# A change to a kernel

A Trainium2 kernel in raw Bass. Each change is traced through the code before it is run; then its result is given, and at the end why.

## The inputs

From the reference program:

~~~python
D_MODEL = 1024
BATCH = 1
SEQ = 512
DEPTH = 1
DEC_BATCH = 8
DEC_SEQ = 1
PAST_LEN = 4096
PAGE_SIZE = 128
HEAD_DIM = 64
ATTN_SCALE = HEAD_DIM ** -0.5
N_HEADS_A = 8
WIDTH_A = N_HEADS_A * HEAD_DIM
SB_BIAS_HI = -5.0
SB_BIAS_LO = -8.0
DILATED_GROUPS = ((128, 1), (512, 4), (2048, 16))
N_GROUPS_B = len(DILATED_GROUPS)
HEADS_PER_GROUP_B = 4
N_HEADS_B = N_GROUPS_B * HEADS_PER_GROUP_B
WIDTH_B = N_HEADS_B * HEAD_DIM
WIDTH_B_OUT = HEADS_PER_GROUP_B * HEAD_DIM
IN_WIDTH = 3 * WIDTH_A + 3 * WIDTH_B + 2 * D_MODEL
Q_BLOCK = 128
N_EXPERT_GROUPS = 4
EXPERTS_PER_GROUP = 8
N_EXPERTS = N_EXPERT_GROUPS * EXPERTS_PER_GROUP
D_EXPERT = 512
TOP_K_INNER = 2
RMS_EPS = 1e-6
kernel_name = "hybrid_stickbreak_dilated_hmoe_step"
~~~

The reference program's inputs, by name, type and shape:

~~~text
x_prompt: float32 [1, 512, 1024]
x_sample: float32 [8, 1, 1024]
cache_k_a: float32 [1, 320, 128, 8, 64]
cache_v_a: float32 [1, 320, 128, 8, 64]
page_table: int32 [8, 32]
cache_kv_b0: float32 [1, 8, 128, 2, 4, 64]
cache_kv_b1: float32 [1, 8, 512, 2, 4, 64]
cache_kv_b2: float32 [1, 8, 2048, 2, 4, 64]
g_attn: float32 [1, 1024]
w_in: float32 [1, 1024, 5888]
b_sb: float32 [1, 8]
w_br_a: float32 [1, 512, 1024]
w_br_b: float32 [1, 256, 1024]
w_o: float32 [1, 1024, 1024]
g_ffn: float32 [1, 1024]
w_group: float32 [1, 1024, 4]
b_group: float32 [1, 4]
w_expert: float32 [1, 1024, 32]
b_expert: float32 [1, 32]
w_gate_e: float32 [1, 32, 1024, 512]
w_up_e: float32 [1, 32, 1024, 512]
w_down_e: float32 [1, 32, 512, 1024]
g_final: float32 [1024]
~~~

## The kernel

This version passes the check below. Parts that the changes do not touch are left out, as marked.

~~~python
from contextlib import ExitStack
import numpy as np
import concourse.bass as bass
from concourse import mybir
F32 = mybir.dt.float32
F32R = mybir.dt.float32r
I32 = mybir.dt.int32
U32 = mybir.dt.uint32
ALU = mybir.AluOpType
ACT = mybir.ActivationFunctionType
AX = mybir.AxisListType.X
P = 128
D = 1024
KC = D // P
SEQ = 512
NB = SEQ // P
DEC = 8
TOK = SEQ + DEC
HD = 64
HA = 8
WA = HA * HD
SLOTS_B = 4
GROUPS = ((128, 1), (512, 4), (2048, 16))
NG = len(GROUPS)
HB = NG * SLOTS_B
WB = HB * HD
WBO = SLOTS_B * HD
# ... lines 28 to 33 left out
TILES = (3 * WA + 3 * WB) // P
GATE_TILES = 2 * D // P
QK_TILES = 2 * (WA + WB) // P
# ... lines 37 to 39 left out
EXPERTS = 32
E_GROUPS = 4
E_PER = EXPERTS // E_GROUPS
FF = 512
FC = FF // P
# ... lines 45 to 51 stand in the diff
OPEN = 1
NBLK = NB + 1
SLOPES = [[2.0 ** (-8.0 * (g * SLOTS_B + s + 1) / HB) for s in range(SLOTS_B)] for g in range(NG)]
def constants():
    p = np.arange(P)[:, None]
# ... lines 57 to 60 left out
    parts = {
        "ident": (p == f),
        "later_eq": (p >= f),
        "before": (p < f),
# ... lines 65 to 68 left out
        "ones": np.ones((P, P)),
        "own_head": (np.arange(WA)[None, :] // HD == p % HA),
        "iota": np.broadcast_to(np.arange(SLOT)[None, :], (P, SLOT)),
        "steps": np.broadcast_to(SLOT * (np.arange(TOK // SLOT)[None, :] + 1), (P, TOK // SLOT)),
        "pair0": (2 * t + 1) * (t < TOK),
        "pair1": (2 * t + 2) * (t < TOK),
        "token": (t + 1) * (t < TOK),
        "real": (t < TOK),
# ... lines 77 to 81 left out
        "row_bias": np.concatenate([-np.array(SLOPES[g])[None, :] * d * (P - p)
                                    for g, (_, d) in enumerate(GROUPS)], axis=1),
        "own_slot": (np.arange(WBO)[None, :] // HD == p % SLOTS_B),
# ... lines 85 to 95 left out
class Chain:
    def __init__(self, eng, sem):
        self.eng, self.sem, self.base, self.k = eng, sem, 0, 0
    def __call__(self, ins):
        self.k += 1
        ins.then_inc(self.sem, 1)
        self.eng.wait_ge(self.sem, self.base + self.k)
    def enter(self, i, per):
        self.before = self.base + self.k
        self.base, self.k = self.before + i * per, 0
    def leave(self, per, trips):
        assert self.k == per, (self.k, per)
        self.base, self.k = self.before + per * trips, 0
class Kernel:
    def __init__(self, nc, ctx, io, at):
        self.nc, self.ctx, self.io, self.at, self.sems = nc, ctx, io, at, []
    def sb(self, name, shape, dt=F32, ctx=None):
        return (ctx or self.ctx).enter_context(self.nc.sbuf_tensor(name, shape, dt))
    def ps(self, name, shape, ctx):
        return ctx.enter_context(self.nc.psum_tensor(name, shape, F32))
    def sem(self, name, ctx):
        sem = ctx.enter_context(self.nc.semaphore(name))
        self.sems.append(sem)
        return sem
    def pool_sem(self, name):
        return self.ctx.enter_context(self.nc.semaphore(name))
# ... lines 122 to 124 left out
    def const(self, name, rows=P):
        a, b = self.at[name]
        first, second = self.at["rel"][0], self.at["row_bias"][0]
        if b <= first:
            return self.consts[0:rows, a:b]
        if b <= second:
            return self.tables_b[0:rows, a - first:b - first]
        return self.tables_d[0:rows, a - second:b - second]
# ... lines 133 to 150 left out
def shift_pieces():
    out = []
    for g, (wlen, _) in enumerate(GROUPS):
# ... lines 154 to 158 left out
def shift(k, eng, pieces):
    for g, at, n in pieces:
        r = SHIFT_RUN if n % SHIFT_RUN == 0 else n
        v = lambda ap: ap.rearrange("b (n r) e -> n b (r e)", r=r)
        eng.dma_start(v(k.io[f"o_kvs{g}"][:, at:at + n, :]),
# ... lines 164 to 171 left out
def wa_of(k):
    return k.qk[:, 0:2 * WA // P, :].rearrange("p c n -> p (c n)")[:, 0:WA // P * D].rearrange("p (c n) -> p c n", n=D)
def wb_of(k):
    return k.scores[:].rearrange("p b h n -> p (b h n)").rearrange("p (c n) -> p c n", n=D)
def gate_of(k, a, b):
    flat = k.ring[:].rearrange("p s n -> p (s n)")
    at = (RING - GATES_FIRST) * ROWS_K * WA if b <= EARLY_TILES else -EARLY_TILES * 2 * TOK
    return flat[:, at + a * 2 * TOK:at + b * 2 * TOK].rearrange("p (c k n) -> p c k n", k=2, n=TOK)
def load_gates(k, sp, part):
    for what in range(2):
        a, b = ((0, EARLY_TILES), (EARLY_TILES, KC))[part]
        sp.dma_start(gate_of(k, a, b)[:, :, what], k.io["gates"].rearrange("p (k c) n -> p k c n", k=2)[:, what, a:b])\
            .then_inc(k.gates_in[part], 16)
def kv_b(k, b, g):
    i = b % (DEC // 2) * NG + g
    return k.qk[:, 2 * WA // P + 2 * (i // 2) + b // (DEC // 2), i % 2 * WBO:(i % 2 + 1) * WBO]
def load_samples_b(k, eng, what, samples, sem):
    for b in samples:
        for g, (_, d) in enumerate(GROUPS):
            eng.dma_start(kv_b(k, b, g), k.io[f"cache_kv_b{g}"][0, b].rearrange(
                "(n d) k h e -> n d k (h e)", d=d)[:, 0, what, :]).then_inc(sem, 16)
def prepare(k):
    nc = k.nc
    with ExitStack() as ctx:
        x = k.v_rows[:].rearrange("p b n -> p (b n)").rearrange("p (b n) -> p b n", n=D)
        junk = k.oT[:].rearrange("p c n -> p (c n)")[:, 0:D]
# ... lines 198 to 213 left out
        with nc.Block() as block:
# ... lines 215 to 242 left out
            def _(dve):
# ... lines 244 to 251 left out
                for b in range(NBLK):
                    r = rows_of(b)
                    dve.wait_ge(turned, b + 1)
                    dve.tensor_tensor(k.hT[:, :, b * P:b * P + r], tr[:, b % 2, :, 0:r],
                                      k.g_attn[:].unsqueeze(2).to_broadcast([P, KC, r]),
# ... lines 257 to 259 left out
                link(dve.tensor_tensor(page_f[:], page_f[:], k.const("page_of").unsqueeze(1).to_broadcast(
# ... lines 261 to 276 left out
def project(k):
    nc = k.nc
    H = TOK // 2
    N = TILES + GATE_TILES
    A = DEC * HA
    HEADS = (("q", 0, 4), ("k", 4, 8), ("v", 8, 12), ("q", 12, 18), ("k", 18, 24), ("v", 24, 30), ("gate", 30, N))
    kind = [what for what, a, b in HEADS for _ in range(a, b)]
    qk_at = {t: n for n, t in enumerate(t for t in range(N) if kind[t] in "qk")}
    with ExitStack() as ctx:
        w, w_in = k.w, k.w_in
        stage = k.sb("stage", [P, 2, TOK], ctx=ctx)
        krows = k.oT[:].rearrange("p c n -> p (c n)")[:, 0:NB * WB].rearrange("p (b n) -> p b n", b=NB)
        qrep = k.sb("q_rep", [P, DEC, WA], ctx=ctx)
# ... lines 290 to 292 left out
        rp = k.ps("rep_ps", [P, 512], ctx)
        flat = qrep[:].rearrange("p b n -> p (b n)")
        wt, run = flat[:, 0:A * PAGES], flat[:, A * PAGES:].rearrange("p (a r) -> p a r", r=ROWS_K)
        flat = k.oT[:].rearrange("p c n -> p (c n)")
# ... lines 297 to 307 left out
        def rows_at(t):
            if kind[t] == "k":
                return krows[:, :, (t - 4 if t < 8 else t - 18) * P:][:, :, 0:P]
            return k.v_rows[:, :, (t - 8 if t < 12 else t - 24 + WA // P) * P:][:, :, 0:P]
        def tile_of(t):
            return k.qk[:, qk_at[t], :] if t in qk_at else stage[:, t % 2, :]
        with nc.Block() as block:
            @block.sync
            def _(sp):
# ... lines 317 to 319 left out
                for m in range(2, N // 2):
# ... lines 321 to 324 left out
                    if m == 6:
                        sp.wait_ge(s["laid"], 8)
                        sp.dma_start(io["o_ka"].rearrange("(b p) n -> p b n", p=P), krows[:, :, 0:WA])\
                            .then_inc(k_out, 16)
                    if m == 8:
                        sp.wait_ge(s["laid"], 12)
                        sp.dma_start(io["o_va"].rearrange("(b p) n -> p b n", p=P), k.v_rows[:, :, 0:WA])\
                            .then_inc(v_out, 16)
                    if m == 14:
                        sp.wait_ge(s["laid"], 24)
                        for g in range(NG):
                            keep = min(GROUPS[g][0], SEQ) // P
                            sp.dma_start(io[f"o_kvp{g}"][:, 0:WBO].rearrange("(b p) n -> p b n", p=P),
                                         krows[:, NB - keep:NB, g * WBO:(g + 1) * WBO]).then_inc(k_out, 16)
                    if m == 17:
                        sp.wait_ge(s["laid"], 30)
                        for g in range(NG):
                            keep = min(GROUPS[g][0], SEQ) // P
                            sp.dma_start(io[f"o_kvp{g}"][:, WBO:2 * WBO].rearrange("(b p) n -> p b n", p=P),
                                         k.v_rows[:, NB - keep:NB, WA + g * WBO:WA + (g + 1) * WBO])\
                                .then_inc(v_out, 16)
                        sp.dma_start(io["o_kas"], k.samp[0:DEC, WA:2 * WA]).then_inc(k_out, 16)
                        sp.dma_start(io["o_vas"], k.samp[0:DEC, 2 * WA:3 * WA]).then_inc(v_out, 16)
                        for g, (wlen, _) in enumerate(GROUPS):
                            for c, sem in ((0, k_out), (1, v_out)):
                                at = 3 * WA + (1 + c) * WB + g * WBO
                                sp.dma_start(io[f"o_kvs{g}"][:, wlen - 1, c * WBO:(c + 1) * WBO],
                                             k.samp[0:DEC, at:at + WBO]).then_inc(sem, 16)
# ... lines 353 to 361 left out
            def _(pe):
                def turn(t):
# ... lines 364 to 370 left out
                    pe.transpose(ts[0:DEC, 0:P], tile_of(t)[:, SEQ:TOK],
                                 k.const("ident")).then_inc(s["turned"], 1)
                def later_keys():
                    pe.wait_ge(s["rep_laid"], DEC)
                    pe.wait_ge(s["totals"], 1)
                    pe.matmul(rp[:], k.const("later"), run[:, :, ROWS_K - 1], start=True, stop=False)
                    pe.matmul(rp[:], k.const("ones"), rest.rearrange("p a g -> p (a g)"), start=False,
                              stop=True).then_inc(s["later"], 1)
                for t in range(N):
# ... lines 380 to 386 left out
                    for half in range(2):
                        for c in range(KC):
                            last = pe.matmul(pp[:, j, half, 0:H], w[:, m % 2, c, j * P:(j + 1) * P],
                                             k.hT[:, c, half * H:(half + 1) * H], start=(c == 0), stop=(c == KC - 1))
# ... lines 391 to 393 left out
                    if 4 <= t < 4 + DEC:
# ... lines 395 to 399 left out
                        pe.matmul(rp[:], k.const("ident", DEC)[:, b:b + 1].to_broadcast([DEC, P]),
                                  k.samp[0:DEC, 0:WA], start=True, stop=True).then_inc(s["rep"], 1)
            @block.scalar
            def _(act):
                def keep(t):
# ... lines 405 to 412 left out
                    if kind[t] == "gate":
                        act.wait_ge(s["kept"], t + 1)
                        act.dma_start(io["gates"][:, t - TILES, :], stage[:, t % 2, :]).then_inc(gate_out[t % 2], 16)
# ... lines 416 to 423 left out
                for t in range(N):
# ... lines 425 to 427 left out
                    if 4 <= t < 4 + DEC:
                        b = t - 4
                        act.wait_ge(s["rep"], b + 1)
                        act.activation(qrep[:, b, :], rp[:], ACT.Copy).then_inc(s["rep_laid"], 1)
                    if t == N - 5:
# ... lines 433 to 435 left out
                        act.activation(wt, wt, ACT.Ln, bias=k.const("ones")[:, 0:1]).then_inc(s["logged"], 1)
# ... lines 437 to 488 left out
def attend(k):
# ... lines 490 to 515 left out
    with ExitStack() as ctx:
# ... lines 517 to 545 left out
        def used_all(eng, b):
            n = N_GROUPS + b * GROUPS_K + GROUPS_K - 1
            eng.wait_ge(k.ring_used[n % RING], n // RING + 1)
        with nc.Block() as block:
# ... lines 550 to 573 left out
            def _(pe):
# ... lines 575 to 623 left out
                def score_b(n, g):
# ... lines 625 to 628 left out
                    for i in range(2):
                        slot = 2 * j + i
# ... lines 631 to 645 left out
                def mix(n, lot):
                    if n < 0 or lot >= len(lots(n)):
                        return
                    j, qb = PAIRS[n]
                    if lot == 0:
                        if n + 2 < HA:
                            pe.wait_ge(s["z_kept"], n + 3)
                        else:
                            pe.wait_ge(s["less"], HA)
                        if n:
                            pe.wait_ge(s["y_kept"], n)
                    pe.wait_ge(s["laid"], lots_before[n] + lot + 1)
                    bl = blocks_of(qb)
                    for c, blk in enumerate(lots(n)[lot]):
                        g, kb = bl[blk]
                        for i in range(2):
                            at = WA + g * WBO + (2 * j + i) * HD
                            last = pe.matmul(mp[i * HD:(i + 1) * HD, :], k.v_rows[:, kb, at:at + HD],
                                             pt[:, (lots_before[n] + lot) % PT, c, i, :], start=(blk == 0),
                                             stop=(blk == len(bl) - 1))
                    last.then_inc(s["mixed"], 1)
# ... lines 667 to 715 left out
            def _(dve):
                def first(h):
# ... lines 718 to 728 left out
                        last = dve.tensor_tensor(soft[:, d], soft[:, d], k.const("before"), ALU.mult)
# ... lines 730 to 795 left out
            def _(act):
# ... lines 797 to 801 left out
                def softplus(h):
# ... lines 803 to 805 left out
                    act.activation(soft[:], soft[:], ACT.Ln, bias=k.const("ones")[:, 0:1]).then_inc(s["logged"], 1)
# ... lines 807 to 809 left out
                def keep_out(i):
                    act.wait_ge(s["o_made"], i + 1)
                    act.activation(k.oT[:, i, 0:SEQ], op[:], ACT.Copy).then_inc(s["o_kept"], 1)
                def keep_columns(b):
                    act.wait_ge(s["col_made"], b + 1)
                    act.activation(k.oT[:, 0:WA // P, SEQ + b], vp[:, 0:WA // P], ACT.Copy).then_inc(s["col_kept"], 1)
# ... lines 816 to 832 left out
                def keep_y(n):
                    j, qb = PAIRS[n]
                    act.wait_ge(s["mixed"], lots_before[n + 1])
                    act.activation(k.oT[:, WA // P + j, qb * P:(qb + 1) * P], mp, ACT.Copy).then_inc(s["y_kept"], 1)
# ... lines 837 to 864 left out
def merge(k):
    nc = k.nc
    BS = DEC * SLOTS_B
# ... lines 868 to 872 left out
    with ExitStack() as ctx:
# ... lines 874 to 900 left out
        ps = k.ps("mg_ps", [P, 8, 512], ctx)
# ... lines 902 to 908 left out
        with nc.Block() as block:
# ... lines 910 to 930 left out
            def _(pe):
                def replicate(b):
                    if b:
                        pe.wait_ge(s["rep_used"], b)
                    for c in range(2):
                        last = pe.matmul(ps[:, 6 + c, 0:HW], k.const("ident", DEC)[:, b:b + 1].to_broadcast([DEC, P]),
                                         k.samp[0:DEC, Q0 + c * HW:Q0 + (c + 1) * HW], start=True, stop=True)
                    last.then_inc(s["rep"], 1)
                def tile(t):
# ... lines 940 to 942 left out
                    for h in range(2):
                        for c in range(CA):
                            last = pe.matmul(ps[:, 2 * (t % 2) + h, 0:H], wa[:, c, n:n + P],
                                             k.oT[:, c, h * H:(h + 1) * H], start=(c == 0), stop=(c == CA - 1))
# ... lines 947 to 951 left out
                    for c in range(CB):
                        last = pe.matmul(ps[:, 4 + t % 2, :], wb[:, c, n:n + P], k.oT[:, CA + c, 0:SEQ],
# ... lines 954 to 983 left out
                def score_rows():
# ... lines 985 to 988 left out
                    for g in range(NG):
                        last = pe.matmul(ps[0:BS, 7, g:g + 1], dn[:, g].rearrange("p b s -> p (b s)"),
                                         k.const("ones", DEC)[:, 0:1], start=True, stop=True)
# ... lines 992 to 1000 left out
                def values():
                    pe.wait_ge(s["laid"], 1)
                    pe.wait_ge(s["values_in"], 16 * DEC * NG)
                    for g in range(NG):
                        pe.matmul(ps[0:BS, 6, 0:WBO], pn[:, g, :], k.samp[0:DEC, V0 + g * WBO:V0 + (g + 1) * WBO],
                                  start=(g == 0), stop=False)
                    for b0 in range(0, DEC, 4):
                        for g in range(NG):
                            for q in range(4):
                                last = pe.matmul(ps[q * BS:(q + 1) * BS, 6, 0:WBO], alone[:, b0 + q, g, :],
# ... lines 1011 to 1019 left out
                def samples_b():
                    pe.wait_ge(s["cols_kept"], 1)
                    for t in range(KC):
                        for c in range(CB):
                            last = pe.matmul(ps[:, 5, t * DEC:(t + 1) * DEC], wb[:, c, t * P:(t + 1) * P],
                                             k.oT[:, CA + c, SEQ:TOK], start=(c == 0), stop=(c == CB - 1))
# ... lines 1026 to 1062 left out
            def _(act):
# ... lines 1064 to 1073 left out
                def place(b):
                    r = rows_of(b)
                    act.wait_ge(s["h_turned"], b + 1)
                    act.activation(hT[:, :, b * P:b * P + r], ps[:, 2:4, :].rearrange("p a (c n) -> p (a c) n", n=P)[
                        :, :, 0:r], ACT.Copy).then_inc(s["placed"], 1)
# ... lines 1079 to 1085 left out
                place(0)
                place(1)
                norm(2)
                act.wait_ge(s["cols"], 1)
                act.activation(k.oT[:, CA:CA + CB, SEQ:TOK], ps[:, 7, 0:CB * DEC].rearrange("p (c b) -> p c b", b=DEC),
                               ACT.Copy).then_inc(s["cols_kept"], 1)
                place(2)
                norm(3)
                norm(4)
                place(3)
                place(4)
            @block.vector
            def _(dve):
                link = Chain(dve, own)
                def mix(t):
                    if t in (0, EARLY_TILES):
                        dve.wait_ge(k.gates_in[t // EARLY_TILES], 32)
                    dve.wait_ge(s["ya"], t + 1)
                    at = 2 * (t % 2)
                    dve.tensor_tensor(mixT[:, t, :].rearrange("p (h n) -> p h n", h=2),
                                      gate(t)[:, 0, :].rearrange("p (h n) -> p h n", h=2), ps[:, at:at + 2, 0:H],
                                      ALU.mult).then_inc(s["part_a"], 1)
                    dve.wait_ge(s["yb"], t + 1)
                    if t:
                        dve.wait_ge(s["mixed"], t)
                    dve.tensor_tensor(part, gate(t)[:, 1, 0:SEQ], ps[:, 4 + t % 2, :], ALU.mult)\
                        .then_inc(s["part_b"], 1)
                    dve.wait_ge(s["part_a"], t + 1)
                    dve.wait_ge(s["part_b"], t + 1)
                    dve.tensor_tensor(mixT[:, t, 0:SEQ], mixT[:, t, 0:SEQ], part, ALU.add).then_inc(s["mixed"], 1)
                def scores(b):
# ... lines 1117 to 1119 left out
                    for g in range(NG):
                        for c in range(2):
                            lo, hi = max(g * WBO, c * HW), min((g + 1) * WBO, (c + 1) * HW)
                            if lo < hi:
                                last = dve.tensor_tensor(prod[:, lo:hi], kv_b(k, b, g)[:, lo - g * WBO:hi - g * WBO],
# ... lines 1125 to 1146 left out
                link(dve.tensor_tensor(prod[0:DEC, :], k.samp[0:DEC, Q0:Q0 + WB], k.samp[0:DEC, K0:K0 + WB], ALU.mult))
                link(dve.tensor_reduce(sn[:].rearrange("p g s -> p (g s)"),
                                       prod[0:DEC, :].rearrange("p (n d) -> p n d", d=HD), axis=AX, op=ALU.add))
                for g in range(NG):
                    link(dve.tensor_tensor(dn[:, g], sn[:, g].unsqueeze(1).to_broadcast([DEC, DEC, SLOTS_B]),
                                           k.const("ident", DEC)[:, 0:DEC].unsqueeze(2).to_broadcast(
                                               [DEC, DEC, SLOTS_B]), ALU.mult))
                for t in range(KC):
                    if t >= 2:
                        scores(t - 2)
                    mix(t)
                for a, e in ((0, EARLY_TILES), (EARLY_TILES, KC)):
                    link(dve.tensor_copy(gate_s[:, a:e], gate_of(k, a, e)[:, :, 1, SEQ:TOK]))
# ... lines 1160 to 1165 left out
                for g in range(NG):
                    last = dve.scalar_tensor_tensor(
                        sc[:, g], sc[:, g], SCALE,
                        k.const("row_bias")[:, g * SLOTS_B:(g + 1) * SLOTS_B].unsqueeze(1).to_broadcast(
# ... lines 1170 to 1176 left out
                link(dve.tensor_scalar(pr[:, :, P:P + 1], ps[0:BS, 7, 0:NG].unsqueeze(2), SCALE, None, ALU.mult))
# ... lines 1178 to 1183 left out
                dve.tensor_tensor(xs[:], pr[:, :, P:P + 1].to_broadcast([BS, NG, DEC]),
                                  k.const("own_sample", BS).unsqueeze(1).to_broadcast([BS, NG, DEC]),
# ... lines 1186 to 1191 left out
                wide = [P, DEC, NG, BS]
                dve.tensor_tensor(alone[:], pt[:].unsqueeze(1).to_broadcast(wide),
                                  k.const("one_sample").rearrange("p (b n) -> p b n", b=DEC).unsqueeze(2)
                                  .to_broadcast(wide), ALU.mult).then_inc(s["laid"], 1)
                add(4)
                dve.wait_ge(s["values"], 1)
                dve.tensor_tensor(om[:], ps[:, 6, 0:WBO], k.const("own_slot"), ALU.mult).then_inc(s["own_kept"], 1)
# ... lines 1199 to 1204 left out
                dve.tensor_tensor(mixT[:, :, SEQ:TOK], mixT[:, :, SEQ:TOK], gate_s[:], ALU.add)\
# ... lines 1206 to 1213 left out
def route(k):
    nc = k.nc
    NR = E_GROUPS + EXPERTS
    MUL = TOK // SLOT
    BIG = 64.0
    done = k.done_semaphores()
    with ExitStack() as ctx:
# ... lines 1221 to 1235 left out
        both = small("both", EXPERTS)
        rank = small("rank", EXPERTS)
        tmp = small("tmp", EXPERTS)
        col = {n: small("col_" + n, 1) for n in ("rank", "full", "pos", "eid", "base", "slot", "some")}
        at_pos = [small(f"at_pos{n}", SLOT) for n in range(2)]
        at_slot = [small(f"at_slot{n}", 2 * ALL_SLOTS) for n in range(2)]
        cmp_ = k.sb("rt_cmp", [P, EXPERTS, MUL], ctx=ctx)
        more = k.sb("rt_more", [P, EXPERTS], ctx=ctx)
        upto = k.sb("rt_upto", [P, EXPERTS], ctx=ctx)
        base = k.sb("rt_base", [P, EXPERTS], ctx=ctx)
        which = k.sb("rt_which", [1, MORE, EXPERTS], ctx=ctx)
# ... lines 1247 to 1253 stand in the diff
            "tables", "slots")}
        own = k.sem("rt_dve", ctx)
# ... lines 1256 to 1265 stand in the diff
                    pool.sem_clear(sem)
            @block.scalar
            def _(act):
                act.wait_ge(s["chosen"], 1)
                act.activation(eg[:], shifted[:], ACT.Exp).then_inc(s["exped"], 1)
                act.wait_ge(s["chosen"], 2)
                act.activation(e2[:], e2[:], ACT.Exp).then_inc(s["exped"], 1)
            @block.tensor
# ... lines 1274 to 1289 stand in the diff
                        n += 1
                last.then_inc(s["tables"], 1)
            @block.vector
            def _(dve):
                link = Chain(dve, own)
                tt = lambda o, a, b, op: link(dve.tensor_tensor(o, a, b, op))
                wide = lambda ap, n: ap.to_broadcast([P, NBLK, n])
                real = k.const("real").unsqueeze(2)
                iota = lambda n: k.const("iota")[:, 0:n].unsqueeze(1).to_broadcast([P, NBLK, n])
                def first_largest(vals, n, most, onehot):
                    link(dve.tensor_reduce(most[:], vals, axis=AX, op=ALU.max))
                    tt(pick[:, :, 0:n], vals, wide(most[:], n), ALU.is_equal)
                    link(dve.scalar_tensor_tensor(pick[:, :, 0:n], pick[:, :, 0:n], -BIG, iota(n), ALU.mult, ALU.add))
                    link(dve.tensor_reduce(low[:], pick[:, :, 0:n], axis=AX, op=ALU.min))
                    tt(onehot[:], pick[:, :, 0:n], wide(low[:], n), ALU.is_equal)
                first_largest(lg[:, :, 0:E_GROUPS], E_GROUPS, mx[0], oh_g)
                dve.tensor_tensor(shifted[:], lg[:, :, 0:E_GROUPS], wide(mx[0][:], E_GROUPS), ALU.subtract)\
                    .then_inc(s["chosen"], 1)
                flat = [P, NBLK, E_GROUPS, E_PER]
                tt(by_g[:], lg[:, :, E_GROUPS:NR].rearrange("p b (g e) -> p b g e", g=E_GROUPS),
                   oh_g[:].unsqueeze(3).to_broadcast(flat), ALU.mult)
# ... lines 1311 to 1315 left out
                for q in range(2):
                    tt(one[q][:], oh_g[:].unsqueeze(3).to_broadcast(flat),
                       oh_k[q][:].unsqueeze(2).to_broadcast(flat), ALU.mult)
                    f = one[q][:].rearrange("p b g e -> p b (g e)")
                    tt(f, f, wide(real, EXPERTS), ALU.mult)
                oh = [o[:].rearrange("p b g e -> p b (g e)") for o in one]
                dve.tensor_tensor(both[:], oh[0], oh[1], ALU.add).then_inc(s["chosen"], 1)
                dve.wait_ge(s["exped"], 2)
                link(dve.tensor_reduce(pg[:], eg[:], axis=AX, op=ALU.add))
                link(dve.reciprocal(pg[:], pg[:]))
                link(dve.tensor_scalar(col["some"][:], e2[:], 1.0, None, ALU.add))
                link(dve.reciprocal(col["some"][:], col["some"][:]))
                tt(k.gate[:, :, 0:1], pg[:], col["some"][:], ALU.mult)
                tt(k.gate[:, :, 1:2], k.gate[:, :, 0:1], e2[:], ALU.mult)
# ... lines 1330 to 1336 stand in the diff
                tt(base[:], upto[:], more[:], ALU.subtract)
                tt(which[:], upto[0:1, :].unsqueeze(1).to_broadcast([1, MORE, EXPERTS]),
                   k.const("iota", 1)[:, 0:MORE].unsqueeze(2).to_broadcast([1, MORE, EXPERTS]), ALU.is_le)
                link(dve.tensor_reduce(eid[:], which[:], axis=AX, op=ALU.add))
                link(dve.tensor_scalar(k.owner[:], eid[:], float(EXPERTS - 1), None, ALU.min))
                link(dve.tensor_copy(k.n_more[:], upto[0:1, EXPERTS - 1:EXPERTS]))
                for q in range(2):
                    def total(out, table):
                        tt(tmp[:], oh[q], table, ALU.mult)
# ... lines 1346 to 1348 left out
                    total(c["eid"], iota(EXPERTS))
                    total(c["base"], base[:].unsqueeze(1).to_broadcast([P, NBLK, EXPERTS]))
                    tt(pick[:], wide(c["rank"][:], MUL), steps.unsqueeze(1).to_broadcast([P, NBLK, MUL]), ALU.is_ge)
# ... lines 1352 to 1355 left out
                    tt(c["slot"][:], c["base"][:], c["full"][:], ALU.add)
                    tt(c["slot"][:], c["slot"][:], c["eid"][:], ALU.subtract)
                    link(dve.tensor_scalar(c["slot"][:], c["slot"][:], float(EXPERTS - 1), None, ALU.add))
                    tt(c["slot"][:], c["slot"][:], c["some"][:], ALU.mult)
                    tt(c["slot"][:], c["slot"][:], c["eid"][:], ALU.add)
                    tt(at_pos[q][:], iota(SLOT), wide(c["pos"][:], SLOT), ALU.is_equal)
                    sl = at_slot[q][:, :, 0:ALL_SLOTS]
# ... lines 1363 to 1370 stand in the diff
                link(dve.tensor_scalar(empty[:], v, 0.0, float(NONE), ALU.is_equal, ALU.mult))
                for n in range(2):
                    part = slice(n * ALL_SLOTS, (n + 1) * ALL_SLOTS)
                    link(dve.scalar_tensor_tensor(k.index[:, n, 0:ALL_SLOTS], v[:, part], -1.0, empty[:, part],
                                                  ALU.add, ALU.add))
def load_half(k, sp, slot, q, e):
    name, c = (("w_gate_e", KC), ("w_up_e", KC), ("w_down_e", FC))[q // 2]
# ... lines 1378 to 1384 stand in the diff
        raw, raw_in = k.raw, k.raw_in
        xg = k.sb("ex_xg", [SLOT, 2, D], ctx=ctx)
        xT = k.sb("ex_xT", [P, KC, SLOT], ctx=ctx)
        sg = k.sb("ex_sg", [SLOT, FF], ctx=ctx)
        hm = k.sb("ex_hm", [SLOT, FF], ctx=ctx)
# ... lines 1390 to 1398 left out
        x_in = [k.pool_sem(f"ex_x_in{j}") for j in range(2)]
        y_out = [k.pool_sem(f"ex_y_out{j}") for j in range(2)]
        from_laid = [k.sem(f"ex_from_laid{j}", ctx) for j in range(2)]
        used = [k.sem(f"ex_used{n}", ctx) for n in range(RING_W)]
        s = {n: k.sem("ex_" + n, ctx) for n in (
# ... lines 1404 to 1430 stand in the diff
                    for j in range(2):
# ... lines 1432 to 1465 stand in the diff
                    pool.dma_start(opened[:, j:j + 1], k.io["g_final"].unsqueeze(0)[:, 0:1]).then_inc(y_out[j], 16)
                def gather(j):
                    pool.indirect_dma_start(xg[:, j, :], None, k.io["h2"], bass.IndirectOffsetOnAxis(
                        ap=from_row[:, j, :], axis=0), bounds_check=TOK - 1, oob_is_err=False).then_inc(x_in[j], 16)
                def x_next(i, j):
                    pool.wait_ge(from_laid[j], i + 2)
# ... lines 1472 to 1478 stand in the diff
                    pool.sem_inc(go_pool, 1)
                    pool.indirect_dma_start(k.io["pairs"], bass.IndirectOffsetOnAxis(ap=to_row[:, j, :], axis=0),
                                            yg[:, j, :], None, bounds_check=2 * TOK - 1,
                                            oob_is_err=False).then_inc(y_out[j], 16)
# ... lines 1483 to 1486 left out
                passes(pool, none, down, x_next, none)
                for j in range(2):
                    pool.wait_ge(y_out[j], 16 * TRIPS + 16)
                    pool.wait_ge(x_in[j], 16 * (TRIPS + 1))
# ... lines 1491 to 1494 left out
                        pool.wait_ge(x_in[j], 16 * (ALL + 1))
            @block.scalar
            def _(act):
                def lay_x(e):
# ... lines 1499 to 1509 stand in the diff
                passes(act, gate_up, down, lambda i, j: lay_x(i * 2 + (j + 1)), none)
            @block.vector
            def _(dve):
                dve.sem_inc(s["h_made"], OPEN)
                def lay(dst, n, slot, j, sem):
                    dve.tensor_copy(dst[:, j, :], k.index[:, n, bass.ds(slot, 1)]).then_inc(sem, 1)
                def gate_up(i, j):
# ... lines 1517 to 1526 stand in the diff
                    lay(from_row, 1, i * 2 + (j + 2), j, from_laid[j])
                def mix(i, j):
                    dve.wait_ge(s["h_turned"], i * 2 + (j + 1) + OPEN)
                    dve.tensor_copy(hmT[:], hp[:, :, 0:SLOT]).then_inc(s["h_laid"], 1)
# ... lines 1531 to 1533 left out
                passes(dve, gate_up, down, x_next, mix)
            @block.tensor
            def _(pe):
                for sem in used:
                    pe.sem_inc(sem, OPEN)
                pe.sem_inc(s["h_turned"], OPEN)
                def turn(i, j):
                    pe.wait_ge(x_in[j], i * 16 + 16)
                    pe.sem_inc(go_pe, 1)
                    v = xg[:, j, :].rearrange("t (p c) -> t c p", c=KC)
                    for c in range(KC):
                        last = pe.transpose(xp[:, c, :], v[:, c, :], k.const("ident", SLOT)[:, 0:SLOT])
# ... lines 1546 to 1554 stand in the diff
                                at = SLOT * (1 - n)
                                last = pe.matmul(gp[at:at + SLOT, j], xT[:, c, :],
                                                 raw[:, slot, c1 * FF:(c1 + 1) * FF],
# ... lines 1558 to 1567 stand in the diff
                                o = c1 * D + h * 512
                                last = pe.matmul(yp[h * SLOT:(h + 1) * SLOT, j], hmT[:, c, :],
                                                 raw[:, slot, o:o + 512], start=(c == 0), stop=(c == FC - 1))
                        last.then_inc(used[slot], 1)
                def x_next(i, j):
                    turn(i + j, 1 - j)
                def mix(i, j):
                    pe.wait_ge(s["h_made"], i * 2 + (j + 1) + OPEN)
                    pe.sem_inc(go_pe, 1)
                    v = hm.rearrange("t (p c) -> t c p", c=FC)
                    for c in range(FC):
                        last = pe.transpose(hp[:, c, 0:SLOT], v[:, c, :], k.const("ident", SLOT)[:, 0:SLOT])
                    last.then_inc(s["h_turned"], 1)
                turn(0, 0)
                passes(pe, gate_up, down, x_next, mix)
def finish(k):
    nc = k.nc
    with ExitStack() as ctx:
# ... lines 1586 to 1648 left out
def outputs():
    out = [("o_y", (SEQ, D)), ("o_ys", (DEC, D)), ("o_ka", (SEQ, WA)), ("o_va", (SEQ, WA)),
           ("o_kas", (DEC, WA)), ("o_vas", (DEC, WA))]
    out += [(f"o_kvp{g}", (min(w, SEQ), 2 * WBO)) for g, (w, _) in enumerate(GROUPS)]
    out += [(f"o_kvs{g}", (DEC, w, 2 * WBO)) for g, (w, _) in enumerate(GROUPS)]
    return out
def build(nc, io, at, stop=99):
    with ExitStack() as ctx:
        k = Kernel(nc, ctx, io, at)
        k.consts = k.sb("consts_sb", [P, at["rel"][0]])
        k.g_attn = k.sb("g_attn_sb", [P, KC])
        k.b_sb = k.sb("b_sb_sb", [P, HA])
# ... lines 1661 to 1668 stand in the diff
        k.lg = k.sb("lg", [P, NBLK, E_GROUPS + EXPERTS])
        k.gate = k.sb("gate", [P, NBLK, 2])
        k.index = k.sb("index", [SLOT, 2, ALL_SLOTS + 2], U32)
# ... lines 1672 to 1677 stand in the diff
            k.ring_in = [k.sem(f"ring_in{n}", inner) for n in range(RING)]
            k.ring_used = [k.sem(f"ring_used{n}", inner) for n in range(RING)]
            k.keys_in = [k.sem(f"keys_in{n}", inner) for n in range(2)]
            k.gates_in = [k.sem(f"gates_in{n}", inner) for n in range(2)]
            k.wa_in, k.wb_in = k.sem("wa_in", inner), k.sem("wb_in", inner)
            with ExitStack() as projecting:
                k.hT = k.sb("hT", [P, KC, TOK], ctx=projecting)
                k.w = k.sb("w_slots", [P, 2, KC, 2 * P], ctx=projecting)
                k.w_in = [k.sem(f"w_in{j}", projecting) for j in range(2)]
                for f in steps[:2]:
                    f(k)
            with ExitStack() as attending:
                k.tables_b = k.sb("tables_b", [P, at["row_bias"][0] - at["rel"][0]], ctx=attending)
                for f in steps[2:3]:
# ... lines 1692 to 1702 stand in the diff
                @block.sync
                def _(sp):
                    sp.wait_ge(k.shifted, 16 * len(shift_pieces()))
def kernel(**inputs):
    import concourse.bacc as bacc
# ... lines 1708 to 1718 left out
    io["h2"] = nc.dram_tensor("h2_rows", (TOK, D), F32).ap()
    io["gates"] = nc.dram_tensor("gate_rows", (P, GATE_TILES, TOK), F32).ap()
    io["pairs"] = nc.dram_tensor("pair_rows", (2 * TOK, D), F32).ap()
# ... lines 1722 to 1725 left out
    return (g[0].reshape(1, SEQ, D), g[1].reshape(DEC, 1, D),
            g[2].reshape(1, 1, SEQ, HA, HD), g[3].reshape(1, 1, SEQ, HA, HD),
            g[4].reshape(1, DEC, 1, HA, HD), g[5].reshape(1, DEC, 1, HA, HD),
            *(g[6 + n].reshape(1, 1, min(w, SEQ), *kv) for n, (w, _) in enumerate(GROUPS)),
            *(g[9 + n].reshape(1, DEC, w, *kv) for n, (w, _) in enumerate(GROUPS)))
~~~

## The check

Each version is built for the chip and then run in the instruction-level simulator with its race detector on. The run must end, and the outputs must be finite and agree with the reference within bounds. A version can fail by a data race, a semaphore race, a deadlock, NaN or inf, wrong values, a read of memory that it has not written, or a refusal by the build. The simulator fills memory that was never written with NaN and refuses most reads of bytes that still belong to an earlier tile. The race detector takes semaphore waits and drains, with what follows from them, as order. Queue order serves between TensorE's matmuls and transposes, except in the row-tile case below; on another engine it does not order a compute instruction's write after an earlier compute instruction's read, whatever the distance. It also counts as data races, when nothing orders them, two engines on one PSUM bank and 32-partition quadrant, reads included; two matmuls from different row tiles of one tiling mode into one bank and quadrant; and two Pool instructions in which different Q7 cores both read or both write the same 16 partitions, the cores being counted from each operand's start partition. A wait on an engine's compute instruction covers its earlier compute instructions. Most reads of SBUF or PSUM bytes last written under another tensor's name are refused, padding included.

## Change 1, to the kernel above

~~~diff
--- before.py
+++ after.py
@@ -45,7 +45,8 @@
 SLOT = 64
 MORE = 16
 ALL_SLOTS = EXPERTS + MORE
-RING_W = 12
+SETS = 3
+RING_W = 6 * SETS
 HALF = KC // 2 * FF
 NONE = 1 << 20
 FAR = 1e30
@@ -1247,7 +1248,6 @@
         eid = k.sb("rt_eid", [1, MORE], ctx=ctx)
         empty = k.sb("rt_empty", [SLOT, 2 * ALL_SLOTS], ctx=ctx)
         rp = k.ps("rt_rp", [P, 512], ctx)
-        cp = k.ps("rt_cp", [P, 512], ctx)
         tp = k.ps("rt_tp", [P, 512], ctx)
         s = {n: k.sem("rt_" + n, ctx) for n in (
             "chosen", "exped", "ranks",
@@ -1256,10 +1256,8 @@
         with nc.Block() as block:
             @block.sync
             def _(sp):
-                for n, slot in enumerate((0, 1, 2, 3, 6, 7, 8, 9)):
-                    load_half(k, sp, slot, (0, 2, 1, 3)[n % 4], n // 4)
-                for n in range(2):
-                    load_half(k, sp, 10 + n, 4 + n, 0)
+                for e in range(SETS):
+                    load_expert(k, sp, e, e)
             @block.gpsimd
             def _(pool):
                 for sem in done:
@@ -1274,16 +1272,18 @@
             def _(pe):
                 pe.wait_ge(s["chosen"], 3)
                 for b in range(NBLK):
-                    for b2 in range(b + 1):
-                        pe.matmul(rp[:, b * EXPERTS:(b + 1) * EXPERTS], k.const("before" if b2 == b else "ones"),
-                                  both[:, b2, :], start=(b2 == 0), stop=(b2 == b))
-                for b in range(NBLK):
-                    last = pe.matmul(cp[:, 0:EXPERTS], k.const("ones"), both[:, b, :], start=(b == 0),
-                                     stop=(b == NBLK - 1))
+                    pe.matmul(rp[:, (b + 1) * EXPERTS:(NBLK + 1) * EXPERTS].rearrange("p (b e) -> p b e", e=EXPERTS),
+                              k.const("ones"), both[:, b:b + 1, :].to_broadcast([P, NBLK - b, EXPERTS]),
+                              start=(b == 0), stop=(b == NBLK - 1), skip_group_check=True)
+                pe.matmul(rp[:, 0:EXPERTS], k.const("before"), both[:, 0, :], start=True, stop=True,
+                          skip_group_check=True)
+                last = pe.matmul(rp[:, EXPERTS:NBLK * EXPERTS], k.const("before"),
+                                 both[:, 1:NBLK, :].rearrange("p b e -> p (b e)"), start=False, stop=True,
+                                 skip_group_check=True)
                 last.then_inc(s["ranks"], 1)
-                pe.wait_ge(s["slots"], 1)
                 n = 0
                 for q in range(2):
+                    pe.wait_ge(s["slots"], q + 1)
                     for b in range(NBLK):
                         last = pe.matmul(tp[0:SLOT, 0:2 * ALL_SLOTS], at_pos[q][:, b, :], at_slot[q][:, b, :],
                                          start=(n == 0), stop=(n == 2 * NBLK - 1))
@@ -1330,7 +1330,7 @@
                 dve.wait_ge(s["ranks"], 1)
                 steps = k.const("steps")
                 link(dve.tensor_copy(rank[:].rearrange("p b e -> p (b e)"), rp[:, 0:NBLK * EXPERTS]))
-                tt(cmp_[:], cp[:, 0:EXPERTS].unsqueeze(2).to_broadcast([P, EXPERTS, MUL]),
+                tt(cmp_[:], rp[:, NBLK * EXPERTS:(NBLK + 1) * EXPERTS].unsqueeze(2).to_broadcast([P, EXPERTS, MUL]),
                    steps.unsqueeze(1).to_broadcast([P, EXPERTS, MUL]), ALU.is_gt)
                 link(dve.tensor_reduce(more[:], cmp_[:], axis=AX, op=ALU.add))
                 link(dve.tensor_tensor_scan(upto[:], k.const("ones")[:, 0:EXPERTS], more[:], 0.0, ALU.mult, ALU.add))
@@ -1363,8 +1363,8 @@
                     sl2 = at_slot[q][:, :, ALL_SLOTS:2 * ALL_SLOTS]
                     tt(sl, iota(ALL_SLOTS), wide(c["slot"][:], ALL_SLOTS), ALU.is_equal)
                     tt(sl2, sl, wide(k.const("token").unsqueeze(2), ALL_SLOTS), ALU.mult)
-                    tt(sl, sl, wide(k.const(f"pair{q}").unsqueeze(2), ALL_SLOTS), ALU.mult)
-                dve.sem_inc(s["slots"], 1)
+                    dve.tensor_tensor(sl, sl, wide(k.const(f"pair{q}").unsqueeze(2), ALL_SLOTS), ALU.mult)\
+                        .then_inc(s["slots"], 1)
                 dve.wait_ge(s["tables"], 1)
                 v = tp[0:SLOT, 0:2 * ALL_SLOTS]
                 link(dve.memset(k.index[:], NONE))
@@ -1378,7 +1378,12 @@
     rows = slice(q % 2 * c // 2, (q % 2 + 1) * c // 2)
     sp.dma_start(k.raw[:, slot].rearrange("p (c n) -> p c n", c=c // 2),
                  k.io[name][0, bass.ds(e, 1)].rearrange("a (p c) n -> p (a c) n", c=c)[:, rows])\
-        .then_inc(k.raw_in[slot // 2], 16)
+        .then_inc(k.raw_in[slot], 16)
+def load_expert(k, sp, which, e, free=None):
+    for n, q in enumerate((0, 2, 1, 3, 4, 5)):
+        if free is not None:
+            free(6 * which + n)
+        load_half(k, sp, 6 * which + n, q, e)
 def experts(k):
     nc = k.nc
     with ExitStack() as ctx:
@@ -1404,27 +1409,25 @@
             "cleared", "turned", "x_laid", "silu", "h_made", "h_turned", "h_laid", "y_high", "y_kept", "to_laid")}
         go_pe, go_pool = k.sem("ex_go_pe", ctx), k.sem("ex_go_pool", ctx)
         TRIPS, ALL = EXPERTS // 2, ALL_SLOTS // 2
-        def gu_slots(j):
-            return [6 * j + n for n in range(4)]
-        def down_slots(j):
-            return (10, 11) if j == 0 else (4, 5)
-        def fills(i, j, what):
-            return i + (0 if what == "down" and j == 1 else 1)
+        FILLS = [len(range(n, EXPERTS, SETS)) for n in range(2)]
+        assert FILLS[0] == FILLS[1]
+        def place(i, j):
+            if isinstance(i, int):
+                return (i * 2 + j) % SETS, (i * 2 + j) // SETS + 1
+            return j, i + (FILLS[0] - TRIPS + 1)
+        def gu_slots(which):
+            return [6 * which + n for n in range(4)]
+        def down_slots(which):
+            return [6 * which + n for n in (4, 5)]
         def passes(eng, gate_up, down, x_next, mix):
-            def pair(i, first):
-                gate_up(i, 0)
-                if not first:
-                    down(i - 1, 1, i)
-                x_next(i, 0)
-                mix(i, 0)
-                gate_up(i, 1)
-                down(i, 0, i + 1)
-                x_next(i, 1)
-                mix(i, 1)
-            pair(0, True)
-            with eng.Fori(1, TRIPS) as i:
-                pair(i, False)
-            down(TRIPS - 1, 1, TRIPS)
+            for i in range(TRIPS):
+                for j in range(2):
+                    gate_up(i, j)
+                    if i or j:
+                        down(i - (1 - j), 1 - j)
+                    x_next(i, j)
+                    mix(i, j)
+            down(TRIPS - 1, 1)
             n = eng.value_load(k.n_more[0:1, 0:1], min_val=0, max_val=MORE)
             with eng.If(n > 0):
                 with eng.Fori(TRIPS, ALL) as i:
@@ -1432,34 +1435,20 @@
                         gate_up(i, j)
                         x_next(i, j)
                         mix(i, j)
-                        down(i, j, i + 1)
+                        down(i, j)
         none = lambda *_: None
         with nc.Block() as block:
             @block.sync
             def _(sp):
-                def load_gu(i, j):
-                    for n, slot in enumerate(gu_slots(j)):
-                        sp.wait_ge(used[slot], i + OPEN)
-                        load_half(k, sp, slot, (0, 2, 1, 3)[n], i * 2 + j)
-                def load_down(i, j, before):
-                    for n, slot in enumerate(down_slots(j)):
-                        sp.wait_ge(used[slot], before + OPEN)
-                        load_half(k, sp, slot, 4 + n, i * 2 + j)
-                with sp.Fori(1, TRIPS) as i:
-                    load_gu(i, 0)
-                    load_down(i - 1, 1, i - 1)
-                    load_gu(i, 1)
-                    load_down(i, 0, i)
-                load_down(TRIPS - 1, 1, TRIPS - 1)
+                for e in range(SETS, EXPERTS):
+                    load_expert(k, sp, e % SETS, e, lambda slot: sp.wait_ge(used[slot], e // SETS + OPEN))
                 n = sp.value_load(k.n_more[0:1, 0:1], min_val=0, max_val=MORE)
                 with sp.If(n > 0):
                     with sp.Fori(TRIPS, ALL) as i:
                         for j in range(2):
                             e = sp.value_load(k.owner[0:1, bass.ds(i * 2 + (j - EXPERTS), 1)], min_val=0,
                                               max_val=EXPERTS - 1)
-                            for n, slot in enumerate((*gu_slots(j), *down_slots(j))):
-                                sp.wait_ge(used[slot], i + OPEN)
-                                load_half(k, sp, slot, (0, 2, 1, 3, 4, 5)[n], e)
+                            load_expert(k, sp, j, e, lambda slot: sp.wait_ge(used[slot], place(i, j)[1] - 1 + OPEN))
             @block.gpsimd
             def _(pool):
                 for j in range(2):
@@ -1472,7 +1461,7 @@
                     pool.wait_ge(s["turned"], i * 2 + (j + 1))
                     pool.sem_inc(go_pool, 1)
                     gather(j)
-                def down(i, j, fill):
+                def down(i, j):
                     pool.wait_ge(s["y_kept"], i * 2 + (j + 1))
                     pool.wait_ge(s["y_high"], i * 2 + (j + 1))
                     pool.wait_ge(s["to_laid"], i * 2 + (j + 1))
@@ -1499,11 +1488,13 @@
                     act.wait_ge(s["turned"], e + 1)
                     act.activation(xT[:], xp[:], ACT.Copy).then_inc(s["x_laid"], 1)
                 def gate_up(i, j):
-                    act.wait_ge(used[gu_slots(j)[3]], fills(i, j, "gu") + OPEN)
+                    which, fill = place(i, j)
+                    act.wait_ge(used[gu_slots(which)[3]], fill + OPEN)
                     act.wait_ge(s["h_made"], i * 2 + j + OPEN)
                     act.activation(sg[:], gp[SLOT:2 * SLOT, j], ACT.Silu).then_inc(s["silu"], 1)
-                def down(i, j, fill):
-                    act.wait_ge(used[down_slots(j)[1]], fill + OPEN)
+                def down(i, j):
+                    which, fill = place(i, j)
+                    act.wait_ge(used[down_slots(which)[1]], fill + OPEN)
                     act.wait_ge(y_out[j], i * 16 + 16)
                     act.activation(yg[:, j, 512:D], yp[SLOT:2 * SLOT, j], ACT.Copy).then_inc(s["y_high"], 1)
                 lay_x(0)
@@ -1517,10 +1508,11 @@
                     dve.wait_ge(s["silu"], i * 2 + (j + 1))
                     dve.wait_ge(s["h_turned"], i * 2 + j + OPEN)
                     dve.tensor_tensor(hm[:], sg[:], gp[0:SLOT, j], ALU.mult).then_inc(s["h_made"], 1)
-                def down(i, j, fill):
+                def down(i, j):
                     dve.wait_ge(y_out[j], i * 16 + 16)
                     lay(to_row, 0, i * 2 + j, j, s["to_laid"])
-                    dve.wait_ge(used[down_slots(j)[1]], fill + OPEN)
+                    which, fill = place(i, j)
+                    dve.wait_ge(used[down_slots(which)[1]], fill + OPEN)
                     dve.tensor_copy(yg[:, j, 0:512], yp[0:SLOT, j]).then_inc(s["y_kept"], 1)
                 def x_next(i, j):
                     dve.wait_ge(x_in[j], i * 16 + 16)
@@ -1546,9 +1538,11 @@
                     last.then_inc(s["turned"], 1)
                 def gate_up(i, j):
                     pe.wait_ge(s["x_laid"], i * 2 + (j + 1))
+                    which, fill = place(i, j)
                     for half in range(2):
-                        slots = gu_slots(j)[2 * half:2 * half + 2]
-                        pe.wait_ge(raw_in[slots[0] // 2], fills(i, j, "gu") * 32)
+                        slots = gu_slots(which)[2 * half:2 * half + 2]
+                        for slot in slots:
+                            pe.wait_ge(raw_in[slot], fill * 16)
                         for c1 in range(KC // 2):
                             c = half * (KC // 2) + c1
                             for n, slot in enumerate(slots):
@@ -1558,10 +1552,11 @@
                                                  start=(c == 0), stop=(c == KC - 1))
                                 if c1 == KC // 2 - 1:
                                     last.then_inc(used[slot], 1)
-                def down(i, j, fill):
+                def down(i, j):
                     pe.wait_ge(s["h_laid"], i * 2 + (j + 1))
-                    pe.wait_ge(raw_in[down_slots(j)[0] // 2], fill * 32)
-                    for half, slot in enumerate(down_slots(j)):
+                    which, fill = place(i, j)
+                    for half, slot in enumerate(down_slots(which)):
+                        pe.wait_ge(raw_in[slot], fill * 16)
                         for c1 in range(FC // 2):
                             c = half * (FC // 2) + c1
                             for h in range(2):
@@ -1661,8 +1656,6 @@
         k.run = k.sb("run_sb", [P, N_GROUPS], U32)
         k.shifted = ctx.enter_context(nc.semaphore("shifted"))
         steps = STEPS[:stop]
-        k.oT = k.sb("oT", [P, (WA + WBO) // P, TOK])
-        k.samp = k.sb("samp", [P, TILES * P])
         k.h2_out = ctx.enter_context(nc.semaphore("h2_out"))
         k.v_rows = k.sb("v_rows", [P, NB, WA + WB])
         k.x1 = k.v_rows[:].rearrange("p b n -> p (b n)").rearrange("p (b n) -> p b n", n=D)
@@ -1672,6 +1665,8 @@
         k.owner = k.sb("owner", [1, MORE], I32)
         k.n_more = k.sb("n_more", [1, 1], I32)
         with ExitStack() as inner:
+            k.oT = k.sb("oT", [P, (WA + WBO) // P, TOK], ctx=inner)
+            k.samp = k.sb("samp", [P, TILES * P], ctx=inner)
             k.qk = k.sb("qk", [P, QK_TILES, TOK], ctx=inner)
             k.scores = k.sb("scores", [P, DEC, HA, PAGES], ctx=inner)
             k.ring = k.sb("ring", [P, RING, ROWS_K * WA], ctx=inner)
@@ -1692,11 +1687,12 @@
                     f(k)
             for f in steps[3:4]:
                 f(k)
-        k.raw = k.sb("raw", [P, RING_W, HALF])
-        k.raw_in = [ctx.enter_context(nc.semaphore(f"raw_in{q}")) for q in range(RING_W // 2)]
-        for f in steps[4:5]:
-            f(k)
-        for f in steps[5:]:
+        with ExitStack() as channel:
+            k.raw = k.sb("raw", [P, RING_W, HALF], ctx=channel)
+            k.raw_in = [channel.enter_context(nc.semaphore(f"raw_in{q}")) for q in range(RING_W)]
+            for f in steps[4:6]:
+                f(k)
+        for f in steps[6:]:
             f(k)
         if stop > 3:
             with nc.Block() as block:
~~~

### Trace

1. The hunks in order:
- Constants: `SETS = 3`, `RING_W = 6 * SETS` = 18 (was 12).
- Route PSUM: `cp` goes. Totals move into `rp` columns 160..191.
- Route sync: loads through `load_expert`, experts 0..2 into slots 0..17.
- Route TensorE: the prefix sums are reformed in the one bank of `rp`, and `s["slots"]` is waited per q.
- Route VectorE: `cmp_` reads `rp[:, 160:192]`, and the `slots` increment moves onto the `sl` product.
- Loaders: one `raw_in` per slot, and the new `load_expert`.
- Experts: `place`, `gu_slots`, `down_slots`, unrolled `passes`, sync loads, and waits on ACT, VectorE and TensorE.
- Build: `oT` and `samp` move into `inner`; `raw` and `raw_in` move into `channel`, which covers `steps[4:6]`.

2. Space. `HALF` = 4·512 floats = 8192 B, so `raw` takes 18·8192 = 147456 B. It grows by 49152 B. `oT` (6·520·4 = 12480 B) and `samp` (3840·4 = 15360 B) leave this phase. With `v_rows` at 20480 B the named part is 167936 B. The experts' `xg` adds 8192 B, and `xT`, `sg`, `hm` about 6 KiB. The limit is about 208 KiB, and the total cannot be formed because several tensors are left out. Nothing printed exceeds it.

3. Route TensorE, the loop. NBLK = 5 and EXPERTS = 32.
- b=0: output columns 32..191, five blocks, moving `both[:, 0:1, :]` broadcast to 5, `start=True`. Bits of columns 32..191 become set.
- b=2: columns 96..191, three blocks, `start=False`. It adds.
- b=4: columns 160..191, one block, and adds.

After the loop, block m in 1..4 holds the column sums of blocks 0..m-1, and block 5 holds the total. Widths match: (5-b)·32 on both sides, with 192 columns at most, within one bank of 512.

4. The two closing matmuls. `pe.matmul(rp[:, 0:EXPERTS], k.const("before"), both[:, 0, :], start=True, ...)` writes columns 0..31. Then `pe.matmul(rp[:, EXPERTS:NBLK * EXPERTS], k.const("before"), ..., start=False, ...)` writes columns 32..159. Does the second one add to the sums of step 3? The Trainium skill's page on PSUM says a first-flag matmul clears the written bits over the whole 2 KiB bank on the quadrants it writes, not only over its own columns. Data stays, but bits do not. The output covers 128 partitions, so all four quadrants are cleared, columns 32..191 included. The next matmul meets clear bits in 32..159 and overwrites. The cross-block sums of blocks 1..4 are lost. `skip_group_check=True` removes the group check's objection.

5. What remains in `rp`: columns 0..31 right; columns 32..159 only the within-block prefix; columns 160..191 the right total, since clearing bits leaves data. `link(dve.tensor_copy(rank[:]...rp[:, 0:NBLK * EXPERTS]))` then takes ranks that restart from 0 in every 128-token block. This holds on every schedule, as TensorE writes land in issue order.

6. Consequence. 520 tokens with two experts each give 1040 pairs. The same (expert, rank) now occurs in several blocks. `at_pos` and `at_slot` are one-hot, and `tp` sums over all blocks, so colliding entries add their `pair` and `token` numbers. For example, tokens t and u that share a place give 2t+1+2u+1, another pair's row or one past 1040. `bounds_check=2 * TOK - 1, oob_is_err=False` skips the latter. The true rows of `pairs` are then written by nobody. `io["pairs"]` is a fresh DRAM tensor, and no printed line fills it beforehand. Never-written memory holds NaN in the simulator. The consumer, `finish`, is left out, but the expert scatter is the only printed producer.

7. VectorE handoff. Can TensorE read `at_pos[0]` or `at_slot[0]` early? Each earlier write goes through `link`, which waits; the last `sl` write increments `slots`, and TensorE waits for q+1. The q=1 pass writes `at_pos[1]` and `at_slot[1]`, so the overlap touches different tensors. Closed by `pe.wait_ge(s["slots"], q + 1)`.

8. `cp` removed: its sole printed reader now uses `rp[:, 160:192]`, after `dve.wait_ge(s["ranks"], 1)`. The increment sits on the last matmul and covers the earlier ones.

9. Ring arithmetic. FILLS = [11, 11], so the assert holds. Expert 0: set 0, fill 1, `raw_in` ≥ 16. Expert 3: set 0, fill 2; sync waits `used` ≥ 1+1 = 2, reached after one use plus OPEN. Expert 31: set 1, fill 11, sync waits 11, that is ten uses. First extra trip i=16, j=0: fill 16 + (11-16+1) = 12, sync waits 12, eleven uses. j=1 gives set 1, also 12. Counts agree. The lambda reads `e`, `i`, `j` at once, so late binding is harmless.

10. Could two loads share a `raw_in` count? Each slot has its own semaphore, and the next load waits for `used[slot]`, incremented by a matmul that follows TensorE's own wait. At most one DMA per slot is in flight.

11. Unrolled `passes`. i=0, j=0: no `down`. j=1: `down(0, 0)`. i=1, j=0: `down(0, 1)`. The tail is `down(15, 1)`. This is the old order, and ACT, VectorE and Pool follow the same function.

12. `channel`: `raw_in` semaphores are freed with non-zero counts and are not in `k.sems`. Whether `finish` receives such a number depends on the allocator and on lines left out. Whether `finish` uses `oT` or `samp` is left out too. Neither carries the verdict.

13. Ranking. The bank clear in step 4 is certain. It makes the routing tables wrong, so rows of `pairs` stay unwritten and the combine should meet NaN. If those rows happened to hold finite data, the result would be merely wrong values. The forecast is a failure, seen first as NaN.

Verdict before the run: it produces NaN or inf (chance of passing: 5 in 100).

### Result

The version produced NaN or inf.

~~~text
NonfiniteError: pair_rows has 245760 nan elements, 93.75%
~~~

## Trying a fix

Step 4 found it. In `pair_rows`, 245760 NaN elements at 93.75% mean 262144 read: 256 rows of 1024, 240 of them unwritten, matching collisions between blocks. The closing `start=True` is at fault; the loop's first matmul already cleared columns 0..31. No other printed group shows this slip.

~~~diff
--- before.py
+++ after.py
@@ -1276,5 +1276,5 @@
                               k.const("ones"), both[:, b:b + 1, :].to_broadcast([P, NBLK - b, EXPERTS]),
                               start=(b == 0), stop=(b == NBLK - 1), skip_group_check=True)
-                pe.matmul(rp[:, 0:EXPERTS], k.const("before"), both[:, 0, :], start=True, stop=True,
+                pe.matmul(rp[:, 0:EXPERTS], k.const("before"), both[:, 0, :], start=False, stop=True,
                           skip_group_check=True)
                 last = pe.matmul(rp[:, EXPERTS:NBLK * EXPERTS], k.const("before"),
~~~

The loop's `b=0` matmul alone clears the bank. Columns 0..31 still have clear bits, so block 0's prefix overwrites there; columns 32..159 keep set bits and the last matmul adds. No count or space changes. What may have been hidden: wrong values in the ring, or `raw_in` numbers released with non-zero counts before `finish`, which rests on left-out lines. The counts traced agree, so a pass is likely. Chance of passing: 88 in 100.

The patched version passed the check.

The pass confirms that opening the bank once, in the loop, is enough, and that nothing behind the first fault fails this check; the patched version was not run on a chip. The patch cures the fault and gives nothing up: the totals stay in `rp`, and no wait was added. The risk named for `raw_in` and `finish` rests on left-out lines, and no run tested that hunk alone.

## Why change 1 failed

By the Trainium skill's page on PSUM, a first-flag matmul clears the written bits of the whole 2 KiB bank in each quadrant that it writes, and a later matmul without the flag overwrites where the bit is clear. Before the change each block's group in `rp` was finished before the next `start=True`, and the total had its own tile `cp`. The page gives the clearing as measured on trn2, so a chip would compute wrong ranks too, raising no error; this run does not show what its unwritten rows would hold.

The trace in hindsight. The forecast was right. Step 4 decided it, and steps 5 and 6 carried it to the unwritten rows. One phrase in step 6 is too strong: "The true rows of `pairs` are then written by nobody". A colliding sum can land on a true row, as the step itself says with "another pair's row"; the finite rows may come from places that did not collide. The counts in steps 2, 3, 9 and 11 recount correctly. Steps 6, 12 and 13 leaned on the left-out `finish`. The doubt of step 12 about `raw_in` was not tested apart: the patched version leaves those semaphores as the change made them, and it passed, but why rests on left-out lines. The pass supports, for the simulator, the ring arithmetic of the 32 unrolled experts and the `slots` handoff, which the patch does not touch. Whether the extra trips of step 9 ran depends on `n_more`, whose value is not printed.

To carry over. When accumulating matmuls over different columns are packed into one PSUM bank, list them in issue order and check that no `start=True` matmul that writes one of the same 32-partition quadrants falls between a partial sum and the `start=False` matmul meant to add to it, even if its columns are disjoint.
